# A change to a kernel

A Trainium2 kernel in Tile. Each change is traced through the code before it is run; then its result is given, and at the end why.

## The inputs

From the reference program:

~~~python
D_MODEL = 2048
BATCH = 1
SEQ = 512
DEPTH = 1
GDN_HEADS = 8
GDN_HEAD_DIM = 128
GDN_CONV = 4
GDN_CHUNK = 64
GDN_QK = GDN_HEADS * GDN_HEAD_DIM
GDN_V = GDN_HEADS * GDN_HEAD_DIM
GDN_CONV_CH = 2 * GDN_QK + GDN_V
MLA_HEADS = 8
QK_NOPE = 128
QK_ROPE = 64
V_HEAD = 128
Q_LORA = 512
KV_LORA = 512
ROPE_THETA = 10000.0
Q_BLOCK = 128
MAX_POS_OFFSET = 1024
MIX_WIDTH = GDN_V + MLA_HEADS * V_HEAD
D_FF = ((8 * D_MODEL + 3 * 256 - 1) // (3 * 256)) * 256
EPS = 1e-6
IN_WIDTH = GDN_CONV_CH + GDN_V + 2 * GDN_HEADS + Q_LORA + KV_LORA + QK_ROPE
IN_SPLITS = (
    GDN_CONV_CH,
    GDN_CONV_CH + GDN_V,
    GDN_CONV_CH + GDN_V + GDN_HEADS,
    GDN_CONV_CH + GDN_V + 2 * GDN_HEADS,
    GDN_CONV_CH + GDN_V + 2 * GDN_HEADS + Q_LORA,
    GDN_CONV_CH + GDN_V + 2 * GDN_HEADS + Q_LORA + KV_LORA,
)
kernel_name = "hymba_gdn_mla_swiglu_layer"
_drawn_inputs = setup_inputs
def setup_inputs(seed: int = 0) -> dict:
    key = jax.random.key(seed)
    ks = jax.random.split(key, 20)
    L = DEPTH
    f32 = jnp.float32
    def nrm(k, shape, fan_in):
        return jax.random.normal(k, shape, f32) * fan_in ** -0.5
    def gain(k, shape):
        return 1.0 + 0.02 * jax.random.normal(k, shape, f32)
    x = jax.random.normal(ks[0], (BATCH, SEQ, D_MODEL), f32)
    offsets = jax.random.randint(ks[1], (BATCH, 1), 0, MAX_POS_OFFSET, dtype=jnp.int32)
    positions = offsets + jnp.arange(SEQ, dtype=jnp.int32)[None, :]
    attn_norm_w = gain(ks[2], (L, D_MODEL))
    w_in = nrm(ks[3], (L, D_MODEL, IN_WIDTH), D_MODEL)
    conv_w = nrm(ks[4], (L, GDN_CONV, GDN_CONV_CH), GDN_CONV)
    a_log = jnp.log(jax.random.uniform(ks[5], (L, GDN_HEADS), f32, 1.0, 16.0))
    dt = jnp.exp(jax.random.uniform(ks[6], (L, GDN_HEADS), f32, math.log(1e-3), math.log(1e-1)))
    dt_bias = dt + jnp.log(-jnp.expm1(-dt))
    gdn_norm_w = gain(ks[7], (L, GDN_HEAD_DIM))
    q_norm_w = gain(ks[8], (L, Q_LORA))
    w_uq = nrm(ks[9], (L, Q_LORA, MLA_HEADS * (QK_NOPE + QK_ROPE)), Q_LORA)
    kv_norm_w = gain(ks[10], (L, KV_LORA))
    w_ukv = nrm(ks[11], (L, KV_LORA, MLA_HEADS * (QK_NOPE + V_HEAD)), KV_LORA)
    mla_out_norm_w = gain(ks[12], (L, V_HEAD))
    w_out = nrm(ks[13], (L, MIX_WIDTH, D_MODEL), MIX_WIDTH)
    ffn_norm_w = gain(ks[14], (L, D_MODEL))
    w_gate = nrm(ks[15], (L, D_MODEL, D_FF), D_MODEL)
    w_up = nrm(ks[16], (L, D_MODEL, D_FF), D_MODEL)
    w_down = nrm(ks[17], (L, D_FF, D_MODEL), D_FF)
    final_norm_w = gain(ks[18], (D_MODEL,))
    return {"x": x, "positions": positions, "attn_norm_w": attn_norm_w, "w_in": w_in,
            "conv_w": conv_w, "a_log": a_log, "dt_bias": dt_bias, "gdn_norm_w": gdn_norm_w,
            "q_norm_w": q_norm_w, "w_uq": w_uq, "kv_norm_w": kv_norm_w, "w_ukv": w_ukv,
            "mla_out_norm_w": mla_out_norm_w, "w_out": w_out, "ffn_norm_w": ffn_norm_w,
            "w_gate": w_gate, "w_up": w_up, "w_down": w_down, "final_norm_w": final_norm_w}
def setup_inputs(seed=0):
    import zlib
    import numpy as np
    out = dict(_drawn_inputs(seed))
    spreads = {}
    factors = {'gdn_norm_w': 7.977,
     'q_norm_w': 5.173,
     'kv_norm_w': 3.342,
     'mla_out_norm_w': 5.109,
     'ffn_norm_w': 4.606,
     'final_norm_w': 2.835}
    for name, (base, spread) in spreads.items():
        noise = np.random.default_rng([zlib.crc32(name.encode()), seed]).standard_normal(out[name].shape)
        drawn = base * np.exp(spread * noise) if base else spread * noise
        out[name] = __import__('jax').numpy.asarray(drawn.astype(out[name].dtype))
    for name, factor in factors.items():
        out[name] = (out[name] * factor).astype(out[name].dtype)
    return out
~~~

## The kernel

This version passes the check below. Parts that the changes do not touch are left out, as marked.

~~~python
import math
from contextlib import ExitStack
import numpy as np
import concourse.bass as bass
import concourse.tile as tile
from concourse import mybir
from concourse._compat import with_exitstack
F32 = mybir.dt.float32
F32R = mybir.dt.float32r
I32 = mybir.dt.int32
AF = mybir.ActivationFunctionType
ALU = mybir.AluOpType
AX = mybir.AxisListType
PSUM = bass.MemoryType.PSUM
P = 128
S = 512
D = 2048
NT = S // P
KD = D // P
NH = 8
DFF = 5632
NFF = DFF // P
EPS = 1e-6
ROPE_THETA = 10000.0
IN_W = 5200
BA0 = 4096
CQ0 = 4112
CKV0 = 4624
KR0 = 5136
SCALE = 192.0 ** -0.5
ORDER = "0pp0p1pppp01p1"
LAST = "0pp0pp011pppppp1"
BASE = 16
NB = P // BASE
LEVELS = (16, 32, 64)
NEG = -1.0e30
C_UP, C_ONE, C_CAUS = (i * P for i in range(3))
C_LV = 3 * P
C_FREQ = C_LV + len(LEVELS) * P
C_SGN = C_FREQ + 1
C_BLK = C_SGN + 1
C_ROW = C_BLK + NB
C_N = C_ROW + BASE
TWO_PI = 2.0 * math.pi
def _pieces():
    out, rest = [], TWO_PI
    for k in range(3):
        e = math.floor(math.log2(rest))
        q = 2.0 ** (e - 8)
        c = math.floor(rest / q) * q
        out.append(c)
        rest -= c
    out.append(float(np.float32(rest)))
    return out
PI_PARTS = _pieces()
def _constants():
    c = np.zeros((P, C_N), np.float32)
    r = np.arange(P)
    c[:, C_UP:C_UP + P] = r[:, None] <= r[None, :]
    c[:, C_ONE:C_ONE + P] = 1.0
    c[:, C_CAUS:C_CAUS + P] = np.where(r[None, :] <= r[:, None], 0.0, NEG)
    c[:, C_BLK:C_BLK + NB] = r[:, None] // BASE == np.arange(NB)[None, :]
    c[:, C_ROW:C_ROW + BASE] = r[:, None] % BASE == np.arange(BASE)[None, :]
    for i, b in enumerate(LEVELS):
        blk = r // b
        m = (blk[:, None] % 2 == 0) & (blk[None, :] == blk[:, None] + 1)
        c[:, C_LV + i * P:C_LV + (i + 1) * P] = m
    half = 32
    inv = np.float32(ROPE_THETA) ** (-np.arange(half, dtype=np.float32) / np.float32(half))
    c[:, C_FREQ] = inv.astype(np.float32)[r % half]
    c[:, C_SGN] = np.where(r % 64 < 32, 1.0, -1.0)
    return c
@with_exitstack
def layer_kernel(ctx: ExitStack, tc: tile.TileContext, x, positions, w_in, a_log, dt_bias, w_uq, w_ukv,
                 w_out, w_gate, w_up, w_down, final_norm_w, first, consts, out):
    nc = tc.nc
    const = ctx.enter_context(tc.tile_pool(name="const", bufs=1))
    wp = ctx.enter_context(tc.tile_pool(name="wp", bufs=3))
    ps = {}
    ps_stack = ctx.enter_context(ExitStack())
    def banks(**tags):
        ps_stack.close()
        ps.clear()
        for tag, n in tags.items():
            ps[tag] = ps_stack.enter_context(tc.tile_pool(name="ps_" + tag, bufs=n, space=PSUM, reuse_waits="tile"))
    def pbank(tag):
        return ps[tag].tile([P, S], F32, name=tag, tag=tag)
    def acc():
        return pbank("acc")
    def bank():
        return pbank("bank")
    banks(acc=4, bank=4)
    def load_w(src, k, n, dst=None):
        raw = wp.tile([P, 1024], F32, name="raw", tag="raw", bufs=2)
        if dst is None:
            hi = wp.tile([P, 1024], F32R, name="whi", tag="whi")
            lo = wp.tile([P, 1024], F32R, name="wlo", tag="wlo")
        else:
            hi, lo = dst
        v = raw[:, :k * n].rearrange("p (k n) -> p k n", k=k)
        off = 0
        for part in (src if isinstance(src, list) else [src]):
            if len(part.shape) == 4:
                w = part.shape[2] * part.shape[3]
                v4 = v[:, :, off:off + w].rearrange("p k (a n) -> p k a n", a=part.shape[2])
                for j in range(k):
                    nc.sync.dma_start(v4[:, j], part[:, j])
            else:
                w = part.shape[2]
                nc.sync.dma_start(v[:, :, off:off + w], part)
            off += w
        nc.scalar.copy(hi[:, :k * n], raw[:, :k * n])
        nc.vector.tensor_tensor(out=lo[:, :k * n], in0=raw[:, :k * n],
                                in1=hi[:, :k * n].bitcast(F32), op=ALU.subtract)
        return (hi[:, :k * n].rearrange("p (k n) -> p k n", k=k),
                lo[:, :k * n].rearrange("p (k n) -> p k n", k=k))
    def mm3(ps, lh, ll, rh, rl, start, stop):
        nc.tensor.matmul(ps, lhsT=lh, rhs=rh, start=start, stop=False)
        nc.tensor.matmul(ps, lhsT=lh, rhs=rl, start=False, stop=False)
        nc.tensor.matmul(ps, lhsT=ll, rhs=rh, start=False, stop=stop)
    def mm(ps, l, r, start=True, stop=True):
        nc.tensor.matmul(ps, lhsT=l, rhs=r, start=start, stop=stop)
    cst = const.tile([P, C_N], F32, name="cst")
    fst = const.tile([P, P], F32, name="fst")
    hn = const.tile([P, 4, NH], F32, name="hn")
    vec = const.tile([P, 2, P], F32, name="vec")
    rbc = const.tile([P, S], F32, name="rbc")
    nhalf = const.tile([P, 8], F32, name="nhalf")
    ident = fst
    upper = cst[:, C_UP:C_UP + P]
    ones = cst[:, C_ONE:C_ONE + P]
    causal = cst[:, C_CAUS:C_CAUS + P]
    def over_tiles(ap):
        return ap.rearrange("p (o c) -> p o c", o=1).broadcast_to([P, NT, P])
    def rsq(out_ap, in_ap):
        nc.gpsimd.tensor_tensor(out=out_ap, in0=in_ap, in1=nhalf[:, :in_ap.shape[1]], op=ALU.pow)
    w_in_v = w_in.rearrange("(k p) n -> p k n", p=P)
    w_uq_v = w_uq.rearrange("(k p) (h c) -> p k h c", p=P, c=192)
    w_ukv_v = w_ukv.rearrange("(k p) (h c) -> p k h c", p=P, c=256)
    w_out_v = w_out.rearrange("(k p) n -> p k n", p=P)
    wg_v = w_gate.rearrange("(k p) n -> p k n", p=P)
    wu_v = w_up.rearrange("(k p) n -> p k n", p=P)
    wd_v = w_down.rearrange("(k p) n -> p k n", p=P)
    left = ExitStack()
    ctx.enter_context(left)
    right = ExitStack()
    ctx.enter_context(right)
    def pool(stack, name, bufs=1, side=None):
        return stack.enter_context(tc.tile_pool(name=name, bufs=bufs, side=side, reuse_waits="tile"))
    pool(right, "edge", side="right").tile([P, 32], F32, name="edge")
    hT_stack = right.enter_context(ExitStack())
    hpool = pool(hT_stack, "hT", side="right")
    hh = hpool.tile([P, KD, S], F32R, name="hh")
    hl = hpool.tile([P, KD, S], F32R, name="hl")
    xv = x.rearrange("(t p) d -> p t d", p=P)
    ssx = const.tile([P, NT, 4], F32, name="ssx")
    st4 = const.tile([P, 8], F32, name="st4")
    rstd = const.tile([P, NT], F32, name="rstd")
# ... lines 159 to 161 left out
    rows = xp.tile([P, 2, P], F32, name="rows", tag="rows", bufs=1)
    nc.sync.dma_start(rows, first[:, 1:3, :])
    nc.sync.dma_start(fst, first[:, 0, :])
    nc.scalar.dma_start(hn[:, 0, :], a_log.rearrange("(o h) -> o h", o=1).broadcast_to([P, NH]))
    nc.scalar.dma_start(hn[:, 1, :], dt_bias.rearrange("(o h) -> o h", o=1).broadcast_to([P, NH]))
    nc.vector.memset(nhalf, -0.5)
    xc = [xp.tile([P, NT, S], F32, name="xc", tag="xc") for _ in range(4)]
    for c in range(4):
        for o, n in ((0, 256), (256, 256)) if c == 0 else ((0, S),):
            nc.sync.dma_start(xc[c][:, :, o:o + n], xv[:, :, c * S + o:c * S + o + n])
        if c < 3:
            pre.append(load_w(w_in_v[:, 4 * c:4 * c + 4, 0:256], 4, 256))
    nc.sync.dma_start(cst, consts)
    vp = bank()
    nc.tensor.transpose(vp[:, P:P + 42], rows[0:42, 1, :], ident[0:42, 0:42])
    nc.vector.tensor_copy(vec[:, 1, 0:42], vp[:, P:P + 42])
    for k in range(KD):
        c, dk = divmod(k, 4)
        tp = bank()
        for t4 in range(NT):
            nc.tensor.transpose(tp[:, t4 * P:(t4 + 1) * P], xc[c][:, t4, dk * P:(dk + 1) * P], ident)
        wk = vec[:, 1, k:k + 1]
        nc.scalar.mul(hh[:, k, :], tp, wk)
        nc.vector.scalar_tensor_tensor(out=hl[:, k, :], in0=tp, scalar=wk,
                                       in1=hh[:, k, :].bitcast(F32), op0=ALU.mult, op1=ALU.subtract)
    vp = bank()
    nc.tensor.transpose(vp[:, 0:96], rows[0:96, 0, :], ident[0:96, 0:96])
    nc.vector.tensor_copy(vec[:, 0, 0:96], vp[:, 0:96])
    for c in range(4):
        for t4 in range(NT):
            jx = xp.tile([P, S], F32, name="jx", tag="jx", bufs=1)
            nc.scalar.activation(jx, xc[c][:, t4, :], AF.Square, accum_out=ssx[:, t4, c:c + 1])
    nc.vector.tensor_reduce(out=st4[:, 0:4], in_=ssx, op=ALU.add, axis=AX.X)
    nc.vector.tensor_scalar(out=st4[:, 0:4], in0=st4[:, 0:4], scalar1=1.0 / D, scalar2=EPS,
                            op0=ALU.mult, op1=ALU.add)
    rsq(rstd, st4[:, 0:4])
    def rows_of(pl_, col, dst, tag, bufs=1):
        dg = pl_.tile([P, NT, P], F32, name="dg", tag=tag, bufs=bufs)
        rp = bank()
        for t4 in range(NT):
            nc.vector.tensor_scalar(out=dg[:, t4, :], in0=ident, scalar1=col[:, t4:t4 + 1], scalar2=None,
                                    op0=ALU.mult)
            mm(rp[:, t4 * P:(t4 + 1) * P], ones, dg[:, t4, :])
        if dst is not None:
            nc.vector.tensor_copy(dst, rp)
        return rp
    rows_of(xp, rstd, rbc, "dg")
    rstd2 = const.tile([P, NT], F32, name="rstd2")
    nc.vector.tensor_tensor(out=rstd2, in0=rstd, in1=rstd, op=ALU.mult)
    xin.close()
# ... lines 212 to 218 left out
    mixg = pool(mix_stack, "mixg").tile([P, NH, S], F32, name="mixg")
    mla_left = left.enter_context(ExitStack())
    cp = pool(mla_left, "cp")
    cqh = cp.tile([P, NT, S], F32R, name="cqh")
    cql = cp.tile([P, NT, S], F32R, name="cql")
    cosT = cp.tile([P, S], F32, name="cosT")
    sinT = cp.tile([P, S], F32, name="sinT")
    kr = [cp.tile([P, S], F32R, name=f"kr{f}") for f in range(2)]
    gd_stack = left.enter_context(ExitStack())
    gd = pool(gd_stack, "gd", bufs=2)
    dram = gd_stack.enter_context(tc.tile_pool(name="dram", bufs=2, space=bass.MemoryType.DRAM))
    def t4view(ap):
        return ap.rearrange("p (t c) -> p t c", t=NT)
    def split(dst_h, dst_l, src, w=None):
        if w is None:
            nc.scalar.copy(dst_h, src)
            nc.vector.tensor_tensor(out=dst_l, in0=src, in1=dst_h.bitcast(F32), op=ALU.subtract)
        else:
            nc.scalar.mul(dst_h, src, w)
            nc.vector.scalar_tensor_tensor(out=dst_l, in0=src, scalar=w, in1=dst_h.bitcast(F32),
                                           op0=ALU.mult, op1=ALU.subtract)
    def rotate(src, his, los, t1, t2):
        nc.vector.tensor_tensor(out=t1, in0=src, in1=cosT, op=ALU.mult)
        for b in range(4):
            o, i = slice(b * 32, b * 32 + 32), slice((b ^ 1) * 32, (b ^ 1) * 32 + 32)
            nc.vector.tensor_tensor(out=t2[o], in0=src[i], in1=sinT[i], op=ALU.mult)
        nc.gpsimd.tensor_tensor(out=t1, in0=t1, in1=t2, op=ALU.add)
        for f in range(2):
            split(his[f], los[f], t1[64 * f:64 * f + 64])
    def row(name, bufs=2):
        return gd.tile([P, S], F32, name="s_" + name, tag=name, bufs=bufs)
    ba = const.tile([P, NT, 16], F32, name="ba")
    def narrow():
        a = acc()
        for kk in range(2):
            ks = slice(8 * kk, 8 * kk + 8)
            wh, wl = load_w([w_in_v[:, ks, KR0:KR0 + 64], w_in_v[:, ks, BA0:BA0 + 16]], 8, 80)
            for j in range(8):
                k = 8 * kk + j
                mm3(a[0:80, :], wh[:, j, :], wl[:, j, :], hh[:, k, :], hl[:, k, :], k == 0, k == KD - 1)
        n80 = row("es")
        nc.vector.tensor_tensor(out=n80[0:80], in0=a[0:80, :], in1=rbc[0:80], op=ALU.mult)
        tp = bank()
        for t4 in range(NT):
            nc.tensor.transpose(tp[:, t4 * P:t4 * P + 80], n80[0:80, t4 * P:(t4 + 1) * P], ident[0:80, 0:80])
        nc.vector.tensor_copy(ba, t4view(tp)[:, :, 64:80])
        krd = row("R")
        nc.scalar.copy(krd[0:64], n80[0:64])
        nc.scalar.copy(krd[64:128], n80[0:64])
        return krd
    sc = const.tile([P, 10, NT, NH], F32, name="sc")
    ea, tt_, ab, e_, z_, pl, beta, g_, gc, dec = (sc[:, i] for i in range(10))
    egc = const.tile([P, NT, NH], F32, name="egc")
    egl = const.tile([P, NT, NH], F32, name="egl")
    def perhead(row):
        return hn[:, row:row + 1, :].broadcast_to([P, NT, NH])
    gT = gd.tile([40, S], F32R, name="gT", tag="gT", bufs=1)
    sel = const.tile([40, NH], F32R, name="sel")
    def gates():
# ... lines 278 to 296 left out
        nc.vector.scalar_tensor_tensor(out=g_, in0=pl, scalar=-1.0, in1=perhead(2), op0=ALU.mult, op1=ALU.mult)
        gp = bank()
        gf = g_.rearrange("p t h -> p (t h)")
        n32 = NT * NH
        mm(gp[:, 0:n32], upper, gf)
        mm(gp[:, n32:2 * n32], ones, gf)
        gps = gp[:, 0:n32].rearrange("p (t h) -> p t h", t=NT)
        glp = gp[:, n32:2 * n32].rearrange("p (t h) -> p t h", t=NT)
        nc.vector.tensor_copy(gc, gps)
        nc.scalar.activation(egc, gc, AF.Exp)
        nc.scalar.activation(egl, glp, AF.Exp)
        nc.vector.tensor_tensor(out=dec, in0=glp, in1=gc, op=ALU.subtract)
        nc.scalar.activation(dec, dec, AF.Exp)
        tg = bank()
        for t4 in range(NT):
            nc.tensor.transpose(tg[0:8, t4 * P:(t4 + 1) * P], gc[:, t4, :], ident)
        nc.vector.memset(gT.bitcast(I32), 0)
        nc.scalar.copy(gT[0:8], tg[0:8, :])
        nc.vector.tensor_tensor(out=gT[32:40], in0=tg[0:8, :], in1=gT[0:8].bitcast(F32), op=ALU.subtract)
        nc.vector.tensor_copy(sel, ident[0:40, 0:8])
        nc.vector.tensor_copy(sel[32:40], ident[32:40, 32:40])
    def rotary_tables():
        pos = gd.tile([P, S], I32, name="pos", tag="kbe", bufs=1)
        nc.scalar.dma_start(pos, positions.broadcast_to([P, S]))
        ang = row("kdec", 1)
        nq = row("vb", 1)
        nq_h = row("qe", 1)
        nc.vector.tensor_copy(ang, pos)
        nc.vector.tensor_scalar(out=ang, in0=ang, scalar1=cst[:, C_FREQ:C_FREQ + 1], scalar2=None, op0=ALU.mult)
        m1 = 1.5 * 2.0 ** 23
        m2 = 1.5 * 2.0 ** 34
        nc.vector.tensor_scalar(out=nq, in0=ang, scalar1=1.0 / TWO_PI, scalar2=m1, op0=ALU.mult, op1=ALU.add)
        nc.vector.tensor_scalar(out=nq, in0=nq, scalar1=m1, scalar2=None, op0=ALU.subtract)
        nc.vector.tensor_scalar(out=nq_h, in0=nq, scalar1=m2, scalar2=None, op0=ALU.add)
        nc.vector.tensor_scalar(out=nq_h, in0=nq_h, scalar1=m2, scalar2=None, op0=ALU.subtract)
        nc.vector.tensor_tensor(out=nq, in0=nq, in1=nq_h, op=ALU.subtract)
        for cpart in PI_PARTS:
            for part in (nq_h, nq):
# ... lines 335 to 339 left out
        nc.vector.tensor_scalar(out=cosT, in0=cosT, scalar1=-2.0, scalar2=1.0, op0=ALU.mult, op1=ALU.add)
        nc.vector.tensor_scalar(out=sinT, in0=sinT, scalar1=cst[:, C_SGN:C_SGN + 1], scalar2=None, op0=ALU.mult)
    heads = {}
    def project(hp, pre=()):
        heads[hp] = [{"kq": gd.tile([P, 2, S], F32, name="kq", tag="kq")} for _ in range(2)]
        for part in range(4):
            accs = [acc() for _ in range(2)]
            c0 = part * 1024 + hp * 256
            for kk in range(4):
                if part == 0 and kk < len(pre):
                    wh, wl = pre[kk]
                else:
                    wh, wl = load_w(w_in_v[:, 4 * kk:4 * kk + 4, c0:c0 + 256], 4, 256)
                for f in range(2):
# ... lines 354 to 359 left out
            for f in range(2):
                hd = heads[hp][f]
                if part == 3:
                    zt = gd.tile([P, S], F32, name="zt", tag="zt")
# ... lines 364 to 368 left out
                u = gd.tile([P, S + 4], F32, name="u", tag="u", bufs=1)
                y = gd.tile([P, S], F32, name="y", tag="y", bufs=1)
# ... lines 371 to 378 left out
                if part == 2:
                    vt = gd.tile([P, S], F32, name="vt", tag="vt", bufs=3)
                    nc.scalar.activation(vt, y, AF.Silu)
                    hd["v"] = vt
                else:
                    nc.scalar.activation(hd["kq"][:, 1 - part, :], y, AF.Silu)
            yield
    def delta(h):
        hd = heads[h // 2][h % 2]
        kT, qT, vT = hd["kq"][:, 0, :], hd["kq"][:, 1, :], hd["v"]
        def sq(name, bufs=2):
            return gd.tile([P, NT, P], F32, name=name, tag=name, bufs=bufs)
        def small(name, n=NT):
            return gd.tile([P, n], F32, name=name, tag=name)
        junk = gd.tile([P, P], F32, name="junk", tag="junk", bufs=1)
        def transposed(src):
            tp = bank()
            for t4 in range(NT):
                nc.tensor.transpose(tp[:, t4 * P:(t4 + 1) * P], src[:, t4 * P:(t4 + 1) * P], ident)
            return t4view(tp)
        ssk, rk, rk2, s1, s2, s3, ssq = (small(n) for n in ("ssk", "rk", "rk2", "s1", "s2", "s3", "ssq"))
        ktm = transposed(kT)
        for t4 in range(NT):
# ... lines 402 to 404 left out
        nc.vector.tensor_tensor(out=s1, in0=beta[:, :, h], in1=rk2, op=ALU.mult)
        gr = bank()
        mm(gr, sel[:, h:h + 1].broadcast_to([40, P]), gT)
        es, bm = sq("es"), sq("bm", 1)
        nc.vector.tensor_tensor(out=es, in0=t4view(gr), in1=gc[:, :, h:h + 1].broadcast_to([P, NT, P]),
                                op=ALU.subtract)
        nc.scalar.activation(es, es, AF.Abs)
        nc.scalar.activation(es, es, AF.Exp, scale=-1.0)
        qe = gd.tile([P, S], F32, name="qe", tag="qe", bufs=1)
        nc.scalar.activation(qe, gr, AF.Exp)
        for tp in range(2):
            kk = bank()
            kv = kk.rearrange("p (t a c) -> p t a c", t=2, a=2)
            for j in range(2):
                sl = slice((2 * tp + j) * P, (2 * tp + j + 1) * P)
                mm(kv[:, j], kT[:, sl], hd["kq"][:, :, sl])
            for j in range(2):
                t4 = 2 * tp + j
                nc.vector.scalar_tensor_tensor(out=bm[:, t4, :], in0=kv[:, j, 0, :], scalar=s1[:, t4:t4 + 1],
                                               in1=es[:, t4, :], op0=ALU.mult, op1=ALU.mult)
            nc.vector.tensor_tensor(out=es[:, 2 * tp:2 * tp + 2, :], in0=kv[:, :, 1, :],
                                    in1=es[:, 2 * tp:2 * tp + 2, :], op=ALU.mult)
        T, R, Y = sq("T", 1), sq("R"), sq("Y", 1)
        blk = cst[:, C_BLK:C_BLK + NB].rearrange("p (o n q) -> p o n q", o=1, q=1)
        dd = gd.tile([P, NT, BASE], F32, name="dd", tag="dd", bufs=1)
        dr = dram.tile([P, NT * BASE], F32, name="dr", tag="dr")
        rep_ = gd.tile([P, BASE, NT, BASE], F32, name="rep", tag="rep", bufs=1)
        xs = gd.tile([P, BASE, NT], F32, name="xs", tag="xs", bufs=1)
        xt = gd.tile([P, BASE, NT], F32, name="xt", tag="xt", bufs=1)
        nc.vector.tensor_tensor(out=Y.rearrange("p t (n c) -> p t n c", c=BASE),
                                in0=bm.rearrange("p t (n c) -> p t n c", c=BASE),
                                in1=blk.broadcast_to([P, NT, NB, BASE]), op=ALU.mult)
        nc.vector.tensor_reduce(out=dd, in_=Y.rearrange("p t (n c) -> p t c n", c=BASE), op=ALU.add, axis=AX.X)
        nc.scalar.dma_start(dr, dd.rearrange("p t c -> p (t c)"))
        nc.scalar.dma_start(rep_.rearrange("p r t c -> p (r t c)"),
                            dr.rearrange("(n o r) q -> n o (r q)", n=NB, o=1).broadcast_to([NB, BASE, BASE * NT * BASE]))
        nc.gpsimd.tensor_copy(xs, cst[:, C_ROW:C_ROW + BASE].rearrange("p (r o) -> p r o", o=1)
                              .broadcast_to([P, BASE, NT]))
        for c in range(BASE - 1):
            n = BASE - 1 - c
            nc.vector.tensor_tensor(out=xt[:, c + 1:], in0=rep_[:, c + 1:, :, c],
                                    in1=xs[:, c:c + 1, :].broadcast_to([P, n, NT]), op=ALU.mult)
            nc.vector.tensor_tensor(out=xs[:, c + 1:], in0=xs[:, c + 1:], in1=xt[:, c + 1:], op=ALU.subtract)
        nc.vector.tensor_tensor(out=R.rearrange("p t (n c) -> p t n c", c=BASE),
                                in0=xs.rearrange("p r (t o) -> p t o r", o=1).broadcast_to([P, NT, NB, BASE]),
                                in1=blk.broadcast_to([P, NT, NB, BASE]), op=ALU.mult)
        def flip(src, dst):
            fp = bank()
            for t4 in range(NT):
                nc.tensor.transpose(fp[:, t4 * P:(t4 + 1) * P], src[:, t4, :], ident)
            nc.scalar.copy(dst, t4view(fp))
        def cols(ap):
            return ap.rearrange("p (t o) -> p t o", o=1).broadcast_to([P, NT, P])
        rsq(rk, ssk)
        nc.vector.scalar_tensor_tensor(out=s3, in0=s1, scalar=-1.0, in1=egc[:, :, h], op0=ALU.mult, op1=ALU.mult)
        nc.vector.tensor_tensor(out=s2, in0=beta[:, :, h], in1=rk, op=ALU.mult)
        kbe, kdec, vb = sq("kbe", 1), sq("kdec", 1), sq("vb", 1)
        nc.vector.tensor_tensor(out=kbe, in0=ktm, in1=cols(s3), op=ALU.mult)
        for t4 in range(NT):
            nc.scalar.mul(kdec[:, t4, :], ktm[:, t4, :], dec[:, t4, h:h + 1])
        vtm = transposed(vT)
        nc.vector.tensor_tensor(out=vb, in0=vtm, in1=cols(s2), op=ALU.mult)
        qtm = transposed(qT)
        for t4 in range(NT):
            nc.scalar.activation(junk, qtm[:, t4, :], AF.Square, accum_out=ssq[:, t4:t4 + 1])
        nc.gpsimd.tensor_tensor(out=qe, in0=qT, in1=qe, op=ALU.mult)
        nc.gpsimd.tensor_tensor(out=es, in0=es, in1=over_tiles(upper), op=ALU.mult)
        yield
        flip(R, T)
        for i, b in enumerate(LEVELS):
            zp = bank()
            for t4 in range(NT):
                mm(zp[:, t4 * P:(t4 + 1) * P], bm[:, t4, :], R[:, t4, :])
            nc.vector.tensor_tensor(out=Y, in0=t4view(zp),
                                    in1=over_tiles(cst[:, C_LV + i * P:C_LV + (i + 1) * P]), op=ALU.mult)
            dp = bank()
            for t4 in range(NT):
                mm(dp[:, t4 * P:(t4 + 1) * P], T[:, t4, :], Y[:, t4, :])
            odd = R.rearrange("p t c -> p (t c)").rearrange("p (n w b) -> p n w b", w=2, b=b)[:, :, 1, :]
            dodd = dp.rearrange("p (n w b) -> p n w b", w=2, b=b)[:, :, 1, :]
            nc.vector.tensor_tensor(out=odd, in0=odd, in1=dodd, op=ALU.subtract)
            if b != LEVELS[-1]:
                flip(R, T)
        wT = gd.tile([P, S], F32, name="wT", tag="vt", bufs=3)
        w_ps = bank()
        for t4 in range(NT):
            mm(w_ps[:, t4 * P:(t4 + 1) * P], kbe[:, t4, :], R[:, t4, :])
        nc.scalar.copy(wT, w_ps)
        op = bank()
        st = None
        for t4 in range(NT):
            sl = slice(t4 * P, (t4 + 1) * P)
            sp = bank()
            mm(sp[:, 0:P], R[:, t4, :], vb[:, t4, :], True, st is None)
            if st is not None:
                mm(sp[:, 0:P], wT[:, sl], st, False, True)
            vn = gd.tile([P, P], F32, name="vn", tag="vn")
            nc.vector.tensor_copy(vn, sp[:, 0:P])
            if st is not None:
                mm(op[:, sl], qe[:, sl], st, True, False)
            mm(op[:, sl], es[:, t4, :], vn, st is None, True)
            if t4 < NT - 1:
                mm(sp[:, P:2 * P], kdec[:, t4, :], vn)
                s_new = gd.tile([P, P], F32, name="st", tag="st")
                if st is None:
                    nc.vector.tensor_copy(s_new, sp[:, P:2 * P])
                else:
                    nc.vector.scalar_tensor_tensor(out=s_new, in0=st, scalar=egl[:, t4, h:h + 1],
                                                   in1=sp[:, P:2 * P], op0=ALU.mult, op1=ALU.add)
                st = s_new
        sso, f = small("sso"), small("f")
        for t4 in range(NT):
            nc.scalar.activation(junk, op[:, t4 * P:(t4 + 1) * P], AF.Square, accum_out=sso[:, t4:t4 + 1])
        nc.vector.tensor_scalar(out=ssq, in0=ssq, scalar1=EPS, scalar2=EPS * P, op0=ALU.add, op1=ALU.mult)
        nc.vector.scalar_tensor_tensor(out=sso, in0=sso, scalar=1.0 / P, in1=ssq, op0=ALU.mult, op1=ALU.add)
        rsq(f, sso)
        on = sq("kbe", 1)
        for t4 in range(NT):
            nc.vector.tensor_scalar(out=on[:, t4, :], in0=op[:, t4 * P:(t4 + 1) * P], scalar1=f[:, t4:t4 + 1],
                                    scalar2=None, op0=ALU.mult)
        yield
        mp = bank()
        for t4 in range(NT):
            nc.tensor.transpose(mp[:, t4 * P:(t4 + 1) * P], on[:, t4, :], ident)
        nc.vector.scalar_tensor_tensor(out=mixg[:, h, :], in0=mp, scalar=gw, in1=hd["z"], op0=ALU.mult, op1=ALU.mult)
        yield
    def latent(c0, accs):
        for pr in range(2):
            a2 = [acc() for _ in range(2)]
# ... lines 534 to 545 left out
    def normed(accs, w4, h_, l_, direct):
        lat = gd.tile([P, NT, S], F32, name="lat", tag="lat", bufs=1)
        lf = [lat[:, f, :] for f in range(NT)]
        ss = gd.tile([P, S], F32, name="ssl", tag="y", bufs=1)
        for f in range(NT):
            src = accs[f]
            if not direct:
                src = lf[f]
                nc.vector.tensor_copy(src, accs[f])
            if f == 0:
                nc.scalar.activation(ss, src, AF.Square)
            else:
                s2 = gd.tile([P, S + 4], F32, name="s2l", tag="u", bufs=1)
                nc.scalar.activation(s2[:, :S], src, AF.Square)
                nc.vector.tensor_tensor(out=ss, in0=ss, in1=s2[:, :S], op=ALU.add)
        sp = bank()
        for t4 in range(NT):
            mm(sp[:, t4 * P:(t4 + 1) * P], ss[:, t4 * P:(t4 + 1) * P], ones)
        col = gd.tile([P, 8], F32, name="col", tag="col")
        nc.vector.tensor_tensor(out=col[:, 4:8], in0=t4view(sp)[:, :, 0], in1=rstd2, op=ALU.mult)
        nc.vector.tensor_scalar(out=col[:, 4:8], in0=col[:, 4:8], scalar1=1.0 / S, scalar2=EPS,
                                op0=ALU.mult, op1=ALU.add)
        rsq(col[:, 0:4], col[:, 4:8])
        nc.vector.tensor_tensor(out=col[:, 0:4], in0=col[:, 0:4], in1=rstd, op=ALU.mult)
        rows_of(gd, col, ss, "Y")
        for f in range(NT):
            src = accs[f] if direct else lf[f]
            nc.vector.scalar_tensor_tensor(out=lf[f], in0=src, scalar=w4[:, f:f + 1], in1=ss,
                                           op0=ALU.mult, op1=ALU.mult)
            split(h_[:, f, :], l_[:, f, :], lf[f])
    cq_ps, ckv_ps = [], []
    def dense():
        for hp in range(NH // 2):
            yield from project(hp, () if hp else pre)
        yield from latent(CQ0, cq_ps)
        normed(cq_ps, qw, cqh, cql, False)
        yield from latent(CKV0, ckv_ps)
# ... lines 583 to 587 left out
    rotary_tables()
    rotate(krd, [kr[1][0:64], kr[0][64:128]], [kr[0][0:64], kr[1][64:128]], row("es"), row("R"))
    for hp in range(NH // 2):
        d0, d1 = delta(2 * hp), delta(2 * hp + 1)
        for g in ORDER if hp < NH // 2 - 1 else LAST:
            next({"0": d0, "1": d1, "p": fill}[g], None)
    hT_stack.close()
    banks(op=1, score=3, acc=2, bank=2)
    x2 = pool(right, "x2", side="right").tile([P, NT, D], F32, name="x2")
    mla_right = right.enter_context(ExitStack())
    ckp = pool(mla_right, "ckv", side="right")
    ckh = ckp.tile([P, NT, S], F32R, name="ckh")
    ckl = ckp.tile([P, NT, S], F32R, name="ckl")
# ... lines 601 to 603 left out
    def mix_group(slot):
        return tuple(mgp[slot].tile([P, 4, S], F32R, name=f"mg{n}", tag=f"mg{n}") for n in "hl")
    def gdn_group(g):
        mh, ml = mix_group("b")
        for h in range(4):
            split(mh[:, h, :], ml[:, h, :], mixg[:, 4 * g + h, :])
        return mh, ml
    def out_part(k0, mg, c, jo=None):
        cs = slice(c * S, (c + 1) * S)
        ws = [load_w(w_out_v[:, k0 + 2 * kk:k0 + 2 * kk + 2, cs], 2, S) for kk in range(2)]
        for t4 in range(NT):
            sl = slice(t4 * P, (t4 + 1) * P)
            a = acc()
            for k in range(4):
                wh, wl = ws[k // 2]
                mm3(a, mg[0][:, k, sl], mg[1][:, k, sl], wh[:, k % 2, :], wl[:, k % 2, :], k == 0, k == 3)
            nc.vector.tensor_tensor(out=x2[:, t4, cs], in0=a, in1=x2[:, t4, cs], op=ALU.add)
            if jo is not None:
                nc.scalar.activation(jo, x2[:, t4, cs], AF.Square, accum_out=ssx[:, t4, c:c + 1])
# ... lines 623 to 627 left out
    out_part(0, mg_g, 0)
    def proj_lat(src, part, n_out):
        wh, wl = load_w(src, NT, 128 * n_out)
        res = []
        for f in range(n_out):
            a = acc()
            fs = slice(f * P, (f + 1) * P)
            for k in range(NT):
                mm3(a, wh[:, k, fs], wl[:, k, fs], part[0][:, k, :], part[1][:, k, :], k == 0, k == NT - 1)
            res.append(a)
        return res
    def q_pair(hp):
        hs = slice(2 * hp, 2 * hp + 2)
        qn = []
        for a in proj_lat(w_uq_v[:, :, hs, 0:128], (cqh, cql), 2):
            th = mp_.tile([P, S], F32R, name="qnh", tag="qnh")
            tl = mp_.tile([P, S], F32R, name="qnl", tag="qnl")
# ... lines 645 to 647 left out
        qr = [mp_.tile([P, S], F32R, name="qr", tag="qr") for _ in range(2)]
        rotate(a, [qr[0][0:64], qr[1][64:128]], [qr[0][64:128], qr[1][0:64]],
               mp_.tile([P, S], F32, name="t1", tag="t1", bufs=1), mp_.tile([P, S], F32, name="t2", tag="t2", bufs=1))
        return qn, qr
    def k_pair(hp):
        kn = []
        for a in proj_lat(w_ukv_v[:, :, 2 * hp:2 * hp + 2, 0:128], (ckh, ckl), 2):
            th = mp_.tile([P, S], F32R, name="knh", tag="knh")
            tl = mp_.tile([P, S], F32R, name="knl", tag="knl")
            split(th, tl, a)
            kn.append((th, tl))
        return kn
    def v_pair(hp):
        wh, wl = load_w(w_ukv_v[:, :, 2 * hp:2 * hp + 2, 128:256], NT, 256)
        v = mp_.tile([P, NT, 256], F32, name="v", tag="v")
        for tp in range(2):
            a = acc()
            for j in range(2):
                t4 = 2 * tp + j
                sl = slice(t4 * P, (t4 + 1) * P)
                for k in range(NT):
                    mm3(a[:, j * 256:(j + 1) * 256], ckh[:, k, sl], ckl[:, k, sl], wh[:, k, :], wl[:, k, :],
                        k == 0, k == NT - 1)
            nc.scalar.copy(v[:, 2 * tp:2 * tp + 2, :].rearrange("p t c -> p (t c)"), a)
        return v
    def attend(h, qn, qr, kn, v, mg):
        rows = slice(64 * (h % 2), 64 * (h % 2) + 64)
        same, other = kr[h % 2], kr[1 - h % 2]
        nm, ssum, sso, f = (mp_.tile([P, NT], F32, name=n, tag=n) for n in ("nmx", "ssum", "sso", "fo"))
        op = pbank("op")
        for i in range(NT):
# ... lines 679 to 681 left out
            seq = [(qn[0][:, qs], kn[0][:, :n]), (qn[0][:, qs], kn[1][:, :n]), (qn[1][:, qs], kn[0][:, :n]),
                   (qr[:, qs], same[:, :n]), (qr[rows, qs], other[rows, :n])]
            for j, (l, r) in enumerate(seq):
                mm(sp[:, :n], l, r, j == 0, j == len(seq) - 1)
            n = (i + 1) * P
            nc.vector.tensor_tensor(out=sp[:, qs], in0=sp[:, qs], in1=causal, op=ALU.add)
            nc.vector.tensor_reduce(out=nm[:, i:i + 1], in_=sp[:, :n], op=ALU.max, axis=AX.X)
            nc.vector.tensor_scalar(out=nm[:, i:i + 1], in0=nm[:, i:i + 1], scalar1=-SCALE, scalar2=None, op0=ALU.mult)
            pr = mp_.tile([P, S], F32, name="pr", tag="pr")
            nc.scalar.activation(pr[:, :n], sp[:, :n], AF.Exp, bias=nm[:, i:i + 1], scale=SCALE,
                                 accum_out=ssum[:, i:i + 1])
            pp = bank()
            for j in range(i + 1):
                nc.tensor.transpose(pp[:, j * P:(j + 1) * P], pr[:, j * P:(j + 1) * P], ident)
            pt = mp_.tile([P, S], F32, name="pt", tag="pt")
            nc.vector.tensor_copy(pt[:, :n], pp[:, :n])
            for j in range(i + 1):
                mm(op[:, qs], pt[:, j * P:(j + 1) * P], v[:, j, (h % 2) * P:(h % 2 + 1) * P], j == 0, j == i)
        junk = mp_.tile([P, P], F32, name="junk2", tag="junk2", bufs=1)
        for t4 in range(NT):
# ... lines 702 to 706 left out
        on = mp_.tile([P, NT, P], F32, name="on", tag="on", bufs=1)
        for t4 in range(NT):
            nc.vector.tensor_scalar(out=on[:, t4, :], in0=op[:, t4 * P:(t4 + 1) * P], scalar1=f[:, t4:t4 + 1],
                                    scalar2=None, op0=ALU.mult)
        yield
        tp = bank()
        for t4 in range(NT):
            nc.tensor.transpose(tp[:, t4 * P:(t4 + 1) * P], on[:, t4, :], ident)
        split(mg[0][:, h % 4, :], mg[1][:, h % 4, :], tp, mw)
        yield
    mg_a = mix_group("a")
    for hp in range(NH // 2):
        qp, kn, v = q_pair(hp), k_pair(hp), v_pair(hp)
        if hp == 2:
            mg_b = mix_group("b")
        a0, a1 = (attend(2 * hp + f, qp[0][f], qp[1][f], kn[f], v, mg_a if hp < 2 else mg_b) for f in range(2))
        if hp < 2:
            if hp:
                mg_g = gdn_group(hp)
            parts = [(4 * hp, mg_g, c) for c in range(hp == 0, 4)]
        else:
            parts = [(8, mg_a, c) for c in range(2 * hp - 4, 2 * hp - 2)]
        next(a0)
# ... lines 730 to 739 left out
    fh = fpool.tile([P, KD, S], F32R, name="fh")
    fl = fpool.tile([P, KD, S], F32R, name="fl")
    jo = fpool.tile([P, S], F32, name="jo")
    def x2_split(c):
        for k in range(4 * c, 4 * c + 4):
            tp = bank()
            for t4 in range(NT):
                nc.tensor.transpose(tp[:, t4 * P:(t4 + 1) * P], x2[:, t4, k * P:(k + 1) * P], ident)
            split(fh[:, k, :], fl[:, k, :], tp, fw[:, k:k + 1])
# ... lines 749 to 754 left out
    fin = ap_.tile([P, D], F32, name="fin", bufs=1)
    nc.scalar.dma_start(fin, final_norm_w.rearrange("(o d) -> o d", o=1).broadcast_to([P, D]))
    def x2_rstd():
        nc.vector.tensor_reduce(out=st4[:, 0:4], in_=ssx, op=ALU.add, axis=AX.X)
        nc.vector.tensor_scalar(out=st4[:, 0:4], in0=st4[:, 0:4], scalar1=1.0 / D, scalar2=EPS,
                                op0=ALU.mult, op1=ALU.add)
        rsq(rstd, st4[:, 0:4])
        rows_of(ap_, rstd, rbc, "dg")
    NG = NFF // 4
    def gate_up(g):
        ah = ap_.tile([P, 4, S], F32R, name="ah", tag="ah")
        al = ap_.tile([P, 4, S], F32R, name="al", tag="al")
        for pr in range(2):
            c0 = g * S + pr * 256
            gs = []
            for w_v in (wg_v, wu_v):
# ... lines 771 to 781 left out
                for f in range(2):
                    if w_v is wg_v:
                        s = ap_.tile([P, S], F32, name="sg", tag="sg", bufs=4)
# ... lines 785 to 792 left out
    def down(g, ah, al):
        for c in range(4):
            cs = slice(c * S, (c + 1) * S)
            ws = [load_w(wd_v[:, 4 * g + 2 * kk:4 * g + 2 * kk + 2, cs], 2, S) for kk in range(2)]
            for t4 in range(NT):
                sl = slice(t4 * P, (t4 + 1) * P)
                a = bank()
                for k in range(4):
                    wh, wl = ws[k // 2]
                    mm3(a, ah[:, k, sl], al[:, k, sl], wh[:, k % 2, :], wl[:, k % 2, :], k == 0, k == 3)
                nc.vector.scalar_tensor_tensor(out=x2[:, t4, cs], in0=a, scalar=rstd[:, t4:t4 + 1],
                                               in1=x2[:, t4, cs], op0=ALU.mult, op1=ALU.add)
# ... lines 805 to 818 left out
    for t4 in range(NT):
        sl = slice(t4 * P, (t4 + 1) * P)
        s1 = ap_.tile([P, 2], F32, name="s1f", tag="s1f")
        ys = []
        for c in range(4):
# ... lines 824 to 830 left out
            jf = ap_.tile([P, S], F32, name="jf", tag="jf", bufs=1)
            nc.scalar.activation(jf, x2[:, t4, cs], AF.Square, accum_out=ssx[:, t4, c:c + 1])
            y = ap_.tile([P, S], F32, name="yf", tag="sg", bufs=4)
# ... lines 834 to 845 left out
_INS = ["x", "positions", "w_in", "a_log", "dt_bias", "w_uq", "w_ukv", "w_out", "w_gate", "w_up", "w_down"]
_NORMS = ["attn_norm_w", "ffn_norm_w", "q_norm_w", "kv_norm_w", "gdn_norm_w", "mla_out_norm_w"]
def _first(inputs):
    f = np.zeros((P, 3, P), np.float32)
    f[:, 0, :] = np.eye(P)
    f[0:96, 1, :] = np.asarray(inputs["conv_w"])[0].reshape(96, P)
    f[0:42, 2, :] = np.concatenate([np.asarray(inputs[n])[0].reshape(-1, P) for n in _NORMS])
    return f
def kernel(**inputs):
# ... lines 855 to 862 left out
    args = [nc.dram_tensor(n, a.shape, mybir.dt.from_np(a.dtype), kind="ExternalInput").ap()
            for n, a in arrays.items()]
    args.append(nc.dram_tensor("out_0", (S, D), F32, kind="ExternalOutput").ap())
# ... lines 866 to 870 left out
~~~

## The check

Each version is built for the chip and then run in the instruction-level simulator with its race detector on. The run must end, and the outputs must be finite and agree with the reference within bounds. A version can fail by a data race, a semaphore race, a deadlock, NaN or inf, wrong values, a read of memory that it has not written, or a refusal by the build. The simulator fills memory that was never written with NaN and refuses most reads of bytes that still belong to an earlier tile. Tile gives a tile its slot at its first write; tiles of one tag take their slots in the order in which the code first writes them, while other ready work may be reordered; a deadlock over slots is found when the kernel is built.

## Change 1, to the kernel above

~~~diff
--- before.py
+++ after.py
@@ -28,15 +28,16 @@
 CKV0 = 4624
 KR0 = 5136
 SCALE = 192.0 ** -0.5
-ORDER = "0pp0p1pppp01p1"
-LAST = "0pp0pp011pppppp1"
+ORDER = "0ppp0p1ppp01p1"
+LAST = "0ppp0p1ppp01ppp1"
 BASE = 16
 NB = P // BASE
 LEVELS = (16, 32, 64)
 NEG = -1.0e30
+HALF = P // 2
 C_UP, C_ONE, C_CAUS = (i * P for i in range(3))
 C_LV = 3 * P
-C_FREQ = C_LV + len(LEVELS) * P
+C_FREQ = C_LV + (len(LEVELS) - 1) * HALF
 C_SGN = C_FREQ + 1
 C_BLK = C_SGN + 1
 C_ROW = C_BLK + NB
@@ -61,10 +62,10 @@
     c[:, C_CAUS:C_CAUS + P] = np.where(r[None, :] <= r[:, None], 0.0, NEG)
     c[:, C_BLK:C_BLK + NB] = r[:, None] // BASE == np.arange(NB)[None, :]
     c[:, C_ROW:C_ROW + BASE] = r[:, None] % BASE == np.arange(BASE)[None, :]
-    for i, b in enumerate(LEVELS):
+    for i, b in enumerate(LEVELS[:-1]):
         blk = r // b
         m = (blk[:, None] % 2 == 0) & (blk[None, :] == blk[:, None] + 1)
-        c[:, C_LV + i * P:C_LV + (i + 1) * P] = m
+        c[:, C_LV + i * HALF:C_LV + (i + 1) * HALF] = m[:, blk % 2 == 1]
     half = 32
     inv = np.float32(ROPE_THETA) ** (-np.arange(half, dtype=np.float32) / np.float32(half))
     c[:, C_FREQ] = inv.astype(np.float32)[r % half]
@@ -131,7 +132,7 @@
     ones = cst[:, C_ONE:C_ONE + P]
     causal = cst[:, C_CAUS:C_CAUS + P]
     def over_tiles(ap):
-        return ap.rearrange("p (o c) -> p o c", o=1).broadcast_to([P, NT, P])
+        return ap.rearrange("p (o c) -> p o c", o=1).broadcast_to([P, NT, ap.shape[1]])
     def rsq(out_ap, in_ap):
         nc.gpsimd.tensor_tensor(out=out_ap, in0=in_ap, in1=nhalf[:, :in_ap.shape[1]], op=ALU.pow)
     w_in_v = w_in.rearrange("(k p) n -> p k n", p=P)
@@ -448,11 +449,6 @@
         nc.vector.tensor_tensor(out=R.rearrange("p t (n c) -> p t n c", c=BASE),
                                 in0=xs.rearrange("p r (t o) -> p t o r", o=1).broadcast_to([P, NT, NB, BASE]),
                                 in1=blk.broadcast_to([P, NT, NB, BASE]), op=ALU.mult)
-        def flip(src, dst):
-            fp = bank()
-            for t4 in range(NT):
-                nc.tensor.transpose(fp[:, t4 * P:(t4 + 1) * P], src[:, t4, :], ident)
-            nc.scalar.copy(dst, t4view(fp))
         def cols(ap):
             return ap.rearrange("p (t o) -> p t o", o=1).broadcast_to([P, NT, P])
         rsq(rk, ssk)
@@ -470,21 +466,28 @@
         nc.gpsimd.tensor_tensor(out=qe, in0=qT, in1=qe, op=ALU.mult)
         nc.gpsimd.tensor_tensor(out=es, in0=es, in1=over_tiles(upper), op=ALU.mult)
         yield
-        flip(R, T)
         for i, b in enumerate(LEVELS):
-            zp = bank()
+            k = HALF if b == HALF else P
+            fp, zp = bank(), bank()
             for t4 in range(NT):
-                mm(zp[:, t4 * P:(t4 + 1) * P], bm[:, t4, :], R[:, t4, :])
-            nc.vector.tensor_tensor(out=Y, in0=t4view(zp),
-                                    in1=over_tiles(cst[:, C_LV + i * P:C_LV + (i + 1) * P]), op=ALU.mult)
+                nc.tensor.transpose(fp[0:k, t4 * k:(t4 + 1) * k], R[0:k, t4, 0:k], ident[0:k, 0:k])
+            nc.scalar.copy(T[0:k, :, 0:k], fp[0:k, 0:NT * k].rearrange("p (t c) -> p t c", t=NT))
+            odd = R.rearrange("p t (n w b) -> p t n w b", w=2, b=b)[:, :, :, 1, :]
+            for t4 in range(NT):
+                mm(zp[0:k, t4 * HALF:(t4 + 1) * HALF], bm[:, t4, 0:k], odd[:, t4])
+            yh = Y[0:k, :, 0:HALF]
+            zv = zp[0:k, 0:NT * HALF].rearrange("p (t c) -> p t c", t=NT)
+            if k == HALF:
+                nc.vector.tensor_copy(yh, zv)
+            else:
+                nc.vector.tensor_tensor(out=yh, in0=zv, op=ALU.mult,
+                                        in1=over_tiles(cst[:, C_LV + i * HALF:C_LV + (i + 1) * HALF]))
             dp = bank()
             for t4 in range(NT):
-                mm(dp[:, t4 * P:(t4 + 1) * P], T[:, t4, :], Y[:, t4, :])
-            odd = R.rearrange("p t c -> p (t c)").rearrange("p (n w b) -> p n w b", w=2, b=b)[:, :, 1, :]
-            dodd = dp.rearrange("p (n w b) -> p n w b", w=2, b=b)[:, :, 1, :]
-            nc.vector.tensor_tensor(out=odd, in0=odd, in1=dodd, op=ALU.subtract)
-            if b != LEVELS[-1]:
-                flip(R, T)
+                mm(dp[0:k, t4 * HALF:(t4 + 1) * HALF], T[0:k, t4, 0:k], yh[:, t4, :])
+            flat = R[0:k].rearrange("p t c -> p (t c)").rearrange("p (n w b) -> p n w b", w=2, b=b)[:, :, 1, :]
+            nc.vector.tensor_tensor(out=flat, in0=flat, op=ALU.subtract,
+                                    in1=dp[0:k, 0:NT * HALF].rearrange("p (n b) -> p n b", b=b))
         wT = gd.tile([P, S], F32, name="wT", tag="vt", bufs=3)
         w_ps = bank()
         for t4 in range(NT):
@@ -518,7 +521,7 @@
         nc.vector.tensor_scalar(out=ssq, in0=ssq, scalar1=EPS, scalar2=EPS * P, op0=ALU.add, op1=ALU.mult)
         nc.vector.scalar_tensor_tensor(out=sso, in0=sso, scalar=1.0 / P, in1=ssq, op0=ALU.mult, op1=ALU.add)
         rsq(f, sso)
-        on = sq("kbe", 1)
+        on = es
         for t4 in range(NT):
             nc.vector.tensor_scalar(out=on[:, t4, :], in0=op[:, t4 * P:(t4 + 1) * P], scalar1=f[:, t4:t4 + 1],
                                     scalar2=None, op0=ALU.mult)
~~~

### Trace

1. Hunks in order.
   - `ORDER` and `LAST` are re-sequenced. `HALF = 64`, and `C_FREQ` becomes `C_LV + 2*64`.
   - The level masks shrink to two 64-column blocks of `cst`.
   - `over_tiles` broadcasts to `ap.shape[1]`.
   - `flip` goes. The level loop now transposes into `fp`, multiplies the odd columns of `R` into `zp`, fills half of `Y`, and forms a compact `dp`. Tags touched: `bank` (4 slots), `T`, `Y`, `R`.
   - `on = es` replaces a `kbe` tile.

2. Constants. `C_LV` = 384 and `C_FREQ` = 512. The masks occupy 384..447 and 448..511, which ends exactly at `C_FREQ`. `m[:, blk % 2 == 1]` has 64 columns for b=16 (4 blocks of 16) and for b=32 (2 blocks of 32). `C_SGN`, `C_BLK`, `C_ROW` and `C_N` follow from `C_FREQ`, so producer and readers move together.

3. `over_tiles`. With `upper` the width is 128, as before. With a level mask it is 64, giving [128,4,64], equal to `yh` and `zv`. No mismatch.

4. Level b=16, k=128. `fp` receives four 128-column transposes, 2048 bytes, one bank. `T` is copied from it. `odd` is [128,4,4,16], so `odd[:, t4]` holds 64 elements, written to `zp[:, t4*64:(t4+1)*64]`. The output is two-dimensional and the moving operand three-dimensional, with equal counts of 64. The three-dimensional moving operand itself is legal in form, as `hd["kq"][:, :, sl]` shows, but there the output is three-dimensional too. The printed lines do not settle whether the builder compares shapes; a small risk remains.
   The mask keeps even row blocks against the next odd block. `dp` = R·Y in compact columns t*64 + n*16 + b. `flat` walks (t c) as (n w b) with w=1, 16 groups of 16, the same order as `dp`'s (n b). Values agree with the old full-width product.

5. Level b=32. `odd` is two runs of 32 and mask index 1 starts at 448. `flat` has 8 groups of 32, and `dp` has 8·32 = 256 columns. Consistent.

6. Level b=64, k=64. Does dropping the mask and half the rows change the result? The mask was ones exactly for rows 0..63 and columns 64..127. `zp[0:64]` contracts all 128 partitions of `bm[:, t4, 0:64]` with `R[:, 64:128]`, whose upper rows are still zero at this level. `T[0:64,:,0:64]` is the transpose of the upper-left block, and `dp[0:64]` is that block times `yh`. `flat` subtracts into rows 0..63, columns 64..127. Every byte read of `T`, `Y`, `fp`, `zp` and `dp` was written in the same trip. Values hold.

7. PSUM. The transposes and the `zp` and `dp` matmuls are each closed single-instruction groups with start=True. The Trainium skill's PSUM page says such a start clears bits, not data, over bank × quadrants, so neighbouring finished columns survive. `fp` and `zp` sit in different banks. The tensor_tensor instructions read at most one PSUM operand (`zv` or `dp`), and GPSIMD reads none.

8. `on = es`. Are all reads of `es` before the overwrite? `mm(op[:, sl], es[:, t4, :], vn, ...)` for all four t4 feeds `sso`, then `f`, then `on`, so data dependence closes it. The slot: `es` has 2 buffers. Head 0 holds one to its last stage while head 1 takes the other, and the next pair's head 0 comes after head 0's final stage. Closed.

9. Order strings. `ORDER` has three 0s, three 1s and eight p's before and after; `LAST` has ten p's both times. Counts of stages are preserved, so each pair's `heads` entry is as far along at each group boundary as before.

10. Tag `vt` (3 slots) in `ORDER`. Passing order: prep0, pp, levels0, p, prep1, pppp. New order: prep0, ppp, levels0, p, prep1, ppp, finish0, levels1, p. If the eight p's carry four parts, two each, part 2's two `vt` tiles come after prep1, in the same tag order as before. `kq` of the next pair's second head still waits for prep1, which needs no `acc`, `u`, `y` or weight slot. Closed as far as printed.

11. `LAST`: what sits between the first and second stage of a delta? `Y` has one buffer. It is first written in stage one (`out=Y.rearrange(...)` with `bm`) and last read in stage two by the `dp` matmuls. `normed` calls `rows_of(gd, col, ss, "Y")`, which takes the same tag for `dg`, and takes `rp = bank()`.
    Suppose `normed(cq_ps, ...)` is traced between stages one and two. `dg` then waits for `Y`, which is freed only by stage two. Stage two's `fp`, `zp` and `dp` are tiles of tag `bank` that follow `rp` in the code, so they cannot be first written before `rp`. `rp`'s first write is `mm(..., ones, dg[:, t4, :])`, which needs `dg`. That is a closed cycle, independent of how many banks are free.

12. Does `normed` land there? The passing `LAST` is 0 pp 0 pp 0 1 1 pppppp 1: only p1 and p2 lie inside a stage-one/stage-two gap. The new one is 0 ppp 0 p 1 ppp 0 1 ppp 1: p1 to p3 lie in head 0's gap, and p5 to p7 in head 1's.
    `latent` is partly left out, so its yield count is not printed. Eight p's per group against one `project` of four parts suggests two yields per part. With the same two per `pr`, `latent` has four yields and `normed` runs at p5, inside head 1's gap, whereas in the passing code p5 follows levels1. Two yields in `latent` would put it at p3, also in a gap. Five or six also hit. Three or eight or more would miss.

13. Other effects of `LAST`. `normed`'s `ss` and `s2` use `y` and `u`, which no delta holds. `col` and `lat` are its own tags. Nothing else closes a cycle.

14. Weighing. The level arithmetic, the constants and `on = es` hold. The riskiest change is the move of fill steps between head 1's first and second stages in `LAST`, where `dg` in tag `Y` and `rp` in tag `bank` close a cycle with `Y`'s last reader. Only the unseen yield count in `latent` stands against it. The forecast is a slot deadlock found when the kernel is built.

Verdict before the run: it deadlocks (chance of passing: 24 in 100).

### Result

The version deadlocked.

~~~text
DeadlockException: Deadlock detected!
Tile dg_4635 (needed by I-4637, InstTensorScalarPtr from kernel.py::203) is waiting for a slot of tag 'Y' of pool 'gd' (bufs=1); all of that tag's slots are held by Y_4417.
Tile ssl_5066 (needed by I-5067, InstActivation from kernel.py::559) is waiting for a slot of tag 'y' of pool 'gd' (bufs=1); all of that tag's slots are held by ssl_4610.
Tile s2l_5071 (needed by I-5072, InstActivation from kernel.py::562) is waiting for a slot of tag 'u' of pool 'gd' (bufs=1); all of that tag's slots are held by s2l_5068.
Tile raw_5310 (needed by I-5313, InstDMACopy from kernel.py::108) is waiting for a slot of tag 'raw' (without tag= or offset=, a tile's tag is its name) of pool 'wp' (bufs=2); all of that tag's slots are held by raw_5231, raw_5267.
Tile whi_5232 (needed by I-5238, InstTensorCopy from kernel.py::113) is waiting for a slot of tag 'whi' (without tag= or offset=, a tile's tag is its name) of pool 'wp' (bufs=3); all of that tag's slots are held by whi_5119, whi_5125, whi_5189.
Tile mgh_5964 (needed by I-5966, InstTensorCopy from kernel.py::235) is waiting for a slot of tag 'mgh' (without tag= or offset=, a tile's tag is its name) of pool 'mgb' (bufs=1); all of that tag's slots are held by mgh_5055.
If the tiles on a line above must be live at the same time, raise bufs= for their tag or give some of them another tag.
  line 869, in kernel: with tile.TileContext(nc) as tc:
~~~

## Trying a fix

Steps 11 and 12 found this: `dg_4635` at line 203 is `normed`'s, and `Y_4417` is the delta tile held from stage one to stage two. A fresh `Y` tile for the levels frees the first after its `tensor_reduce`, keeping `LAST` and adding no tag.

~~~diff
--- before.py
+++ after.py
@@ -467,4 +467,5 @@
         nc.gpsimd.tensor_tensor(out=es, in0=es, in1=over_tiles(upper), op=ALU.mult)
         yield
+        Y = sq("Y", 1)
         for i, b in enumerate(LEVELS):
             k = HALF if b == HALF else P
~~~

No data passes in `Y` between the stages, so the order becomes stage-one `Y`, `dg`, levels' `Y`, each released by work that precedes the next in the code. `rp` can then be written and `bank` moves on. Each level writes the part of `Y` that it reads, and the space is unchanged. The other lines of the message look like followers. What weighs against it is the compact level arithmetic, which has not yet run. Chance of passing: 87 in 100.

The patched version passed the check.

The run confirms that splitting `Y` removes the deadlock and that the compact level arithmetic holds in the simulator; the patched version was not run on a chip. The patch cures the fault and keeps `LAST` as changed. It gives up freedom: levels traced after `normed` first write `Y` only once `normed`'s `dg` is released. A separate tag for that `dg` would be another place to mend, at the price of space.

## Why change 1 failed

A tile holds its slot from its first write to its last use, even where no data passes between. The rule comes from the check: tiles of one tag are first written in code order. In the passing kernel `LAST = "0pp0pp011pppppp1"` ran head 1's first two stages back to back, so from p3 on no fill step met a held `Y`.

On a chip. The build stops while the instructions are being ordered, so no program exists and nothing reaches a chip.

The trace in hindsight. The forecast was right. Step 11 decided it, and step 12 placed `normed` in the gap. Its miss list, "Three or eight or more would miss", leaves out seven: by its own count seven yields put `normed` at p8, after head 1's second stage, so three or seven and more miss. The placement at p5 rested on a guess, because the yields of `latent` and the start of `fill` are in lines left out. The message settles that `dg` meets a held `Y`, though not the exact fill step, and it does not name the bank link. Step 4's doubt about a two-dimensional output with a three-dimensional moving operand is settled for the check by the patched version, which keeps those matmuls and passes.

To carry over. When the interleaving of generators over shared tags is changed, list for each gap between two stages the tiles held across it, and check whether any step in the gap asks for a tag whose slots are all held, while the last reader of a holder needs something that comes only after that step, be it its data or a later tile of a shared tag.
